# A change to a kernel

A Trainium2 kernel in Tile. Each change is traced through the code before it is run; then its result is given, and at the end why.

## The reference

~~~python
import numpy as np
def setup_inputs():
    return {
        "x": np.random.randn(8192, 8192).astype(np.float32),
        "k": 1,
    }
def reference(x: np.ndarray, k: int) -> np.ndarray:
    return np.rot90(x, k)
import numpy as _np_drawn
_drawn = setup_inputs
def setup_inputs():
    _np_drawn.random.seed(146725708)
    return _drawn()
~~~

## The kernel

This version passes the check below.

~~~python
import copy
import concourse.bass as bass
import concourse.tile as tile
from concourse import mybir
P = 128
R = 1024
T = R // P
W = 4096
G = 4
J = W // (G * P)
CH = G * P
F = G * R
SLOTS = T * J - 1
END = T // 2
H = 2
LAND = 2
OUTS = 3
FEW = 16
LEFT = 4
LINE = 1024
HEAD = 224
def whole_reads(nc):
    for fn in nc.m.functions:
        for block in fn.blocks:
            for n, ins in enumerate(block.instructions):
                if not isinstance(ins, mybir.InstDMACopy):
                    continue
                src = ins.ins[0]
                ap = [list(d) for d in src.ap]
                if len(ap) == 3 and ap[2][0] == 1 and ap[1][0] == ap[2][1]:
                    ap = [ap[0], [1, 1], [1, ap[1][1] * ap[2][1]]]
                    block.instructions[n] = copy.replace(
                        ins,
                        ins=[copy.replace(src, ap=ap)],
                        ant_dge_precooked=False,
                    )
def slot(kk, t, j):
    at = t * J + j if kk % 2 == 0 else J + t + j * T
    return (at + kk // 2 * (J + 1)) % SLOTS
def kernel_body(tc: tile.TileContext, x: bass.AP, k: bass.AP, out: bass.AP):
    nc = tc.nc
    assert k == 1, f"only k=1 supported, got {k}"
    nc.at_finalize(whole_reads)
    N, M = x.shape
    dt = x.dtype
    macros = [(r0, c0) for r0 in range(0, N, R) for c0 in range(0, M, W)]
    KK = len(macros)
    n_out = KK * J
    n_load = KK * T
    assert T == J
    outs = [(kk, range(T), [j]) for kk in range(KK - 1) for j in range(J)]
    wide = T // END
    for t in range(0, T, END):
        for j in range(0, J, wide):
            outs.append((KK - 1, range(t, t + END), range(j, j + wide)))
    assert len(outs) == n_out
    n_few = n_out - J + 2
    kk, ts, js = outs[n_few]
    assert len(js) == 2 and END * P * H * G == F
    blocks = [(j, g * P, P) for j in reversed(js) for g in range(G)]
    few = [[(js[-1], g * P // 2 + h * FEW, P // 2) for g in range(G)] for h in range(H)]
    outs[n_few] = (kk, ts, js, few)
    outs.insert(n_few + 1, (kk, ts, js, [blocks[2 : 2 + G], blocks[2 + G :]]))
    n_out += 1
    def halves(n):
        if len(outs[n]) == 4:
            return outs[n][3]
        blocks = [(j, g * P, P) for j in reversed(outs[n][2]) for g in range(G)]
        return [blocks[: len(blocks) // H], blocks[len(blocks) // H :]]
    order = [(kk, a, b) for kk in range(KK) for a in range(T) for b in range(J)]
    for i, (kk, t, j) in enumerate(order):
        if i >= SLOTS:
            pk, pj, pt = order[i - SLOTS]
            assert slot(kk, t, j) == slot(pk, pt, pj)
    with tc.tile_critical():
        head = nc.alloc_sbuf_tensor("head", [P, HEAD], dt)
        ident, scratch = head[:, :P], head[:, P : P + 1]
        bufs = [nc.alloc_sbuf_tensor(f"buf{i}", [P, F], dt) for i in range(LAND + OUTS)]
        ring = nc.alloc_sbuf_tensor("ring", [P, SLOTS * CH], dt)
        for b in bufs:
            assert nc.lookup_mloc(b).addr % LINE == 0
        ps = [
            nc.alloc_psum_tensor(f"ps{h}", [P, F // H], mybir.dt.float32)
            for h in range(H)
        ]
        s_id = nc.alloc_semaphore("s_id")
        s_land = [nc.alloc_semaphore(f"s_land{i}") for i in range(LAND + OUTS)]
        s_store = [nc.alloc_semaphore(f"s_store{i}") for i in range(LAND + OUTS)]
        s_rev = nc.alloc_semaphore("s_rev")
        s_first = nc.alloc_semaphore("s_first")
        s_half = nc.alloc_semaphore("s_half")
        s_ev = [nc.alloc_semaphore(f"s_ev{h}") for h in range(H)]
        s_few = nc.alloc_semaphore("s_few")
        def load_buf(m):
            if m < T:
                return m % (LAND + OUTS)
            return LAND + 2 if m == T else (m - T - 1) % LAND
        def out_buf(n):
            e = n - (KK * J - J)
            if e < 0:
                return LAND + (n + 1) % OUTS
            ends = [load_buf(n_load - 2)]
            ends += [LAND + (KK * J - J + i + 1) % OUTS for i in range(OUTS)]
            ends += [load_buf(n_load - 1)]
            few = n_few - (KK * J - J)
            if e != few:
                ends.pop(few)
                e -= e > few
            return ends[e % len(ends)]
        def room_for(e, n):
            b = out_buf(n)
            stores = [i for i in range(n) if out_buf(i) == b]
            loads = [i for i in range(n_load) if load_buf(i) == b]
            assert n_few not in stores
            if stores:
                e.wait_ge(s_store[b], 16 * len(stores))
            elif loads:
                e.wait_ge(s_rev, rev[loads[-1], J - 1])
        def evict(n, h):
            parts = halves(n)
            width = parts[h][0][2]
            f = len(parts[h]) * len(outs[n][1]) * P
            return (
                bufs[out_buf(n)][:width, h * F // H : h * F // H + f],
                ps[h][:width, :f],
            )
        pieces, rev = {}, {}
        done = 0
        for m in range(n_load):
            kk, t = divmod(m, T)
            got = []
            if m >= T:
                full = (s_half, H * (m - T + 1))
                first = (s_first, m - T + 2)
            else:
                full = None
                first = (s_first, 1) if t == T - 1 else None
            begin = wide if kk == KK - 1 else 1
            cuts = [0, begin, J - 1, J] if t == T - 1 else [0, J - 1, J]
            if m < T - 1:
                cuts = [0, J]
            for lo, hi in zip(cuts[:-1], cuts[1:]):
                got.append((lo, hi, first if hi == J else full if lo == 0 else None))
                done += 1
                for j in range(lo, hi):
                    rev[m, j] = done
            pieces[m] = got
        def runs(kk, t, lo, hi):
            at = [slot(kk, t, j) for j in range(lo, hi)]
            i = 0
            while i < len(at):
                n = 1
                step = at[i + 1] - at[i] if i + 1 < len(at) else 1
                if step > 0:
                    while i + n < len(at) and at[i + n] - at[i + n - 1] == step:
                        n += 1
                else:
                    step = 1
                yield lo + i, n, at[i], step
                i += n
        def load(e, m):
            r0, c0 = macros[m // T]
            b = load_buf(m)
            e.dma_start(
                out=bufs[b][:], in_=x[r0 + m % T * P : r0 + (m % T + 1) * P, c0 : c0 + W]
            ).then_inc(s_land[b], 16)
        def uses_before(n_or_m, buf):
            return sum(buf(i) == buf(n_or_m) for i in range(n_or_m))
        for m in range(LAND + OUTS):
            load(nc.sync, m)
        with nc.Block() as block:
            @block.gpsimd
            def _(e):
                e.memset(ident, 0.0).then_inc(s_id, 1)
                e.wait_ge(s_id, 1)
                e.affine_select(
                    out=ident,
                    in_=ident,
                    compare_op=mybir.AluOpType.not_equal,
                    fill=1.0,
                    base=0,
                    pattern=[[-1, P]],
                    channel_multiplier=1,
                ).then_inc(s_id, 1)
            @block.sync
            def _(e):
                for m in range(LAND + OUTS, n_load):
                    last = [i for i in range(m) if load_buf(i) == load_buf(m)]
                    e.wait_ge(s_rev, rev[last[-1], J - 1])
                    load(e, m)
                kk, ts, js, _ = outs[n_few]
                b = out_buf(n_few)
                top = M - macros[kk][1] - (js[-1] + 1) * CH
                left = macros[kk][0] + ts[0] * P
                rows = len(ts) * P
                for h in range(H):
                    e.wait_ge(s_ev[h], n_few + 1)
                    for at in (0, 2 * FEW):
                        for d in range(LEFT):
                            first = top + h * FEW + at + d
                            e.dma_start(
                                out=bass.AP(
                                    tensor=out.tensor,
                                    offset=out[first : first + 1, left : left + 1].offset,
                                    ap=[[LEFT * M, FEW // LEFT], [4 * FEW * M, G], [1, rows]],
                                ),
                                in_=bufs[b][
                                    at + d : at + FEW : LEFT, h * F // H : (h + 1) * F // H
                                ].rearrange("m (g f) -> m g f", f=rows),
                            ).then_inc(s_few, 16)
                e.wait_ge(s_few, 16 * 2 * H * LEFT)
                for b in range(LAND + OUTS):
                    n = sum(out_buf(i) == b and i != n_few for i in range(n_out))
                    if n:
                        e.wait_ge(s_store[b], 16 * n)
            @block.vector
            def _(e):
                for m in range(n_load):
                    kk, t = divmod(m, T)
                    b = load_buf(m)
                    a = bufs[b][:].rearrange("p (j c) -> p j c", c=CH)
                    e.wait_ge(s_land[b], 16 * (uses_before(m, load_buf) + 1))
                    for lo, hi, wait in pieces[m]:
                        if wait:
                            e.wait_ge(*wait)
                        for j, n, at, step in runs(kk, t, lo, hi):
                            v = ring[:, at * CH : (at + (n - 1) * step + 1) * CH]
                            i = e.tensor_copy(
                                out=bass.AP(
                                    tensor=v.tensor,
                                    offset=v.offset,
                                    ap=[v.ap[0], [step * CH, n], [1, CH]],
                                ),
                                in_=a[:, j : j + n, ::-1],
                            )
                        i.then_inc(s_rev, 1)
                for n in range(KK * J - J, n_out):
                    room_for(e, n)
                    e.wait_ge(s_half, H * (n + 1))
                    out_v, in_v = evict(n, H - 1)
                    e.tensor_copy(out=out_v, in_=in_v).then_inc(s_ev[H - 1], 1)
            @block.tensor
            def _(e):
                seen = {}
                def wait(sem, n):
                    if seen.get(sem, 0) < n:
                        seen[sem] = n
                        e.wait_ge(sem, n)
                e.wait_ge(s_id, 2)
                for n, (kk, ts, js, *_) in enumerate(outs):
                    parts = halves(n)
                    rows = len(ts) * P
                    def transpose(t, h, b):
                        j, off, width = parts[h][b]
                        if n:
                            wait(s_ev[h], n)
                        wait(s_rev, rev[kk * T + t, j])
                        at = slot(kk, t, j) * CH + off
                        f = b * rows + (t - ts[0]) * P
                        i = e.transpose(
                            ps[h][:width, f : f + P], ring[:, at : at + width], ident
                        )
                        if t == ts[-1] and b == len(parts[h]) - 1:
                            i.then_inc(s_half, 1)
                        elif t == ts[0] and h == H - 1 and b == len(parts[h]) - 1:
                            i.then_inc(s_first, 1)
                    order = [
                        (t, h, b) for h in range(H) for b in range(len(parts[h])) for t in ts
                    ]
                    if js[0] == 0 and kk < KK - 1:
                        order.sort()
                    for t, h, b in order:
                        transpose(t, h, b)
            @block.scalar
            def _(e):
                e.wait_ge(s_id, 2)
                e.copy(scratch, ident[:, :1])
                for n, (kk, ts, js, *_) in enumerate(outs):
                    r0, c0 = macros[kk]
                    parts = halves(n)
                    rows = len(ts) * P
                    b = out_buf(n)
                    room_for(e, n)
                    for h in range(H if kk < KK - 1 else H - 1):
                        e.wait_ge(s_half, H * n + h + 1)
                        out_v, in_v = evict(n, h)
                        e.copy(out_v, in_v).then_inc(s_ev[h], 1)
                    if n == n_few:
                        continue
                    groups = sum(len(part) for part in parts)
                    top = M - c0 - js[0] * CH - groups * P
                    left = r0 + ts[0] * P
                    for h in range(H):
                        e.wait_ge(s_ev[h], n + 1)
                    e.dma_start(
                        out=out[top : top + groups * P, left : left + rows].rearrange(
                            "(g m) f -> m g f", m=P
                        ),
                        in_=bufs[b][:, : groups * rows].rearrange("m (g f) -> m g f", f=rows),
                    ).then_inc(s_store[b], 16)
_INS = ['x', 'k']
_OUTS = [((8192, 8192), 'float32')]
_NUMBERS = {'k': 1}
def kernel(**inputs):
    import numpy as _np
    import concourse.bacc as _bacc
    import concourse.tile as _tile
    from concourse import mybir as _mybir
    from concourse.bass_utils import run_bass_kernel_spmd as _run
    nc = _bacc.Bacc("TRN2", target_bir_lowering=False, num_devices=1)
    arrays, args = {}, []
    for name in _INS:
        if name in _NUMBERS:
            args.append(_NUMBERS[name])
            continue
        a = _np.ascontiguousarray(inputs[name])
        if a.dtype.kind in "iu":
            a = a.astype(_np.int64)
        arrays[f"in_{name}_dram"] = a
        args.append(nc.dram_tensor(f"in_{name}_dram", a.shape, _mybir.dt.from_np(a.dtype), kind="ExternalInput").ap())
    for i, (shape, dtype) in enumerate(_OUTS):
        dt = _mybir.dt.from_np(_np.dtype(dtype))
        args.append(nc.dram_tensor(f"out_{i}_dram", shape, dt, kind="ExternalOutput").ap())
    with _tile.TileContext(nc) as tc:
        kernel_body(tc, *args)
    r = _run(nc, [arrays], core_ids=[0])
    got = tuple(r.results[0][f"out_{i}_dram"] for i in range(len(_OUTS)))
    return got[0]
~~~

## The check

Each version is built for the chip and then run in the instruction-level simulator with its race detector on. The run must end, and the outputs must be finite and agree with the reference within bounds. A version can fail by a data race, a semaphore race, a deadlock, NaN or inf, wrong values, a read of memory that it has not written, or a refusal by the build. The simulator fills memory that was never written with NaN and refuses most reads of bytes that still belong to an earlier tile. Tile gives a tile its slot at its first write; tiles of one tag take their slots in the order in which the code first writes them, while other ready work may be reordered; a deadlock over slots is found when the kernel is built. The race detector takes semaphore waits and drains, with what follows from them, as order. Queue order serves between TensorE's matmuls and transposes, except in the row-tile case below; on another engine it does not order a compute instruction's write after an earlier compute instruction's read, whatever the distance. It also counts as data races, when nothing orders them, two engines on one PSUM bank and 32-partition quadrant, reads included; two matmuls from different row tiles of one tiling mode into one bank and quadrant; and two Pool instructions in which different Q7 cores both read or both write the same 16 partitions, the cores being counted from each operand's start partition. A wait on an engine's compute instruction covers its earlier compute instructions. Most reads of SBUF or PSUM bytes last written under another tensor's name are refused, padding included.

## Change 1, to the kernel above

~~~diff
--- before.py
+++ after.py
@@ -11,12 +11,16 @@
 CH = G * P
 F = G * R
 SLOTS = T * J - 1
+Q = 32
+BY_DVE = 8
+BY_PE = [0, 4]
 END = T // 2
 H = 2
 LAND = 2
 OUTS = 3
 FEW = 16
 LEFT = 4
+FEW_AT = 3
 LINE = 1024
 HEAD = 224
 def whole_reads(nc):
@@ -35,8 +39,7 @@
                         ant_dge_precooked=False,
                     )
 def slot(kk, t, j):
-    at = t * J + j if kk % 2 == 0 else J + t + j * T
-    return (at + kk // 2 * (J + 1)) % SLOTS
+    return t * J + j if kk % 2 == 0 else j * J + t
 def kernel_body(tc: tile.TileContext, x: bass.AP, k: bass.AP, out: bass.AP):
     nc = tc.nc
     assert k == 1, f"only k=1 supported, got {k}"
@@ -54,24 +57,31 @@
         for j in range(0, J, wide):
             outs.append((KK - 1, range(t, t + END), range(j, j + wide)))
     assert len(outs) == n_out
-    n_few = n_out - J + 2
-    kk, ts, js = outs[n_few]
+    outs = [(*o, [(j, g * P, P) for j in reversed(o[2]) for g in range(G)]) for o in outs]
+    n_few = n_out - FEW_AT
+    kk, ts, js, blocks = outs[n_few]
     assert len(js) == 2 and END * P * H * G == F
-    blocks = [(j, g * P, P) for j in reversed(js) for g in range(G)]
-    few = [[(js[-1], g * P // 2 + h * FEW, P // 2) for g in range(G)] for h in range(H)]
+    few = [(js[-1], g * P // 2 + h * FEW, P // 2) for h in range(H) for g in range(G)]
     outs[n_few] = (kk, ts, js, few)
-    outs.insert(n_few + 1, (kk, ts, js, [blocks[2 : 2 + G], blocks[2 + G :]]))
+    outs.insert(n_few + 1, (kk, ts, js, blocks[2:]))
     n_out += 1
-    def halves(n):
-        if len(outs[n]) == 4:
-            return outs[n][3]
-        blocks = [(j, g * P, P) for j in reversed(outs[n][2]) for g in range(G)]
-        return [blocks[: len(blocks) // H], blocks[len(blocks) // H :]]
-    order = [(kk, a, b) for kk in range(KK) for a in range(T) for b in range(J)]
-    for i, (kk, t, j) in enumerate(order):
-        if i >= SLOTS:
-            pk, pj, pt = order[i - SLOTS]
-            assert slot(kk, t, j) == slot(pk, pt, pj)
+    def in_quadrants(kk, j):
+        return kk < KK - 1 and j not in BY_PE
+    moved = [in_quadrants(kk, js[0]) for kk, _, js, _ in outs]
+    parts, seen = {}, 0
+    for n, (kk, ts, js, blocks) in enumerate(outs):
+        if moved[n]:
+            continue
+        end = len(blocks) * len(ts) * P
+        ends = [F // H, F - CH, F] if kk < KK - 1 else [F // H, end]
+        parts[n] = []
+        for i, (lo, hi) in enumerate(zip([0, *ends], ends)):
+            parts[n].append((seen, i % H, lo, hi))
+            seen += 1
+    def moved_until(n):
+        return sum(moved[: n + 1])
+    def turned_until(n):
+        return sum(len(parts[i]) for i in range(n + 1) if i in parts)
     with tc.tile_critical():
         head = nc.alloc_sbuf_tensor("head", [P, HEAD], dt)
         ident, scratch = head[:, :P], head[:, P : P + 1]
@@ -83,13 +93,15 @@
             nc.alloc_psum_tensor(f"ps{h}", [P, F // H], mybir.dt.float32)
             for h in range(H)
         ]
+        corner = ps[1][:, F // H - CH :]
         s_id = nc.alloc_semaphore("s_id")
         s_land = [nc.alloc_semaphore(f"s_land{i}") for i in range(LAND + OUTS)]
         s_store = [nc.alloc_semaphore(f"s_store{i}") for i in range(LAND + OUTS)]
         s_rev = nc.alloc_semaphore("s_rev")
-        s_first = nc.alloc_semaphore("s_first")
         s_half = nc.alloc_semaphore("s_half")
-        s_ev = [nc.alloc_semaphore(f"s_ev{h}") for h in range(H)]
+        s_ev = nc.alloc_semaphore("s_ev")
+        s_dve = nc.alloc_semaphore("s_dve")
+        s_act = nc.alloc_semaphore("s_act")
         s_few = nc.alloc_semaphore("s_few")
         def load_buf(m):
             if m < T:
@@ -102,10 +114,6 @@
             ends = [load_buf(n_load - 2)]
             ends += [LAND + (KK * J - J + i + 1) % OUTS for i in range(OUTS)]
             ends += [load_buf(n_load - 1)]
-            few = n_few - (KK * J - J)
-            if e != few:
-                ends.pop(few)
-                e -= e > few
             return ends[e % len(ends)]
         def room_for(e, n):
             b = out_buf(n)
@@ -116,48 +124,75 @@
                 e.wait_ge(s_store[b], 16 * len(stores))
             elif loads:
                 e.wait_ge(s_rev, rev[loads[-1], J - 1])
-        def evict(n, h):
-            parts = halves(n)
-            width = parts[h][0][2]
-            f = len(parts[h]) * len(outs[n][1]) * P
-            return (
-                bufs[out_buf(n)][:width, h * F // H : h * F // H + f],
-                ps[h][:width, :f],
-            )
+        def neighbours(js):
+            cuts = [i for i in range(1, len(js)) if js[i] != js[i - 1] + 1]
+            return [js[lo:hi] for lo, hi in zip([0, *cuts], [*cuts, len(js)])]
         pieces, rev = {}, {}
         done = 0
         for m in range(n_load):
             kk, t = divmod(m, T)
-            got = []
-            if m >= T:
-                full = (s_half, H * (m - T + 1))
-                first = (s_first, m - T + 2)
+            by_pe = list(range(J)) if kk == KK - 1 else BY_PE
+            rest = [j for j in range(J) if j not in by_pe]
+            if t < T - 1:
+                got = [js for js in (by_pe, rest) if js]
             else:
-                full = None
-                first = (s_first, 1) if t == T - 1 else None
-            begin = wide if kk == KK - 1 else 1
-            cuts = [0, begin, J - 1, J] if t == T - 1 else [0, J - 1, J]
-            if m < T - 1:
-                cuts = [0, J]
-            for lo, hi in zip(cuts[:-1], cuts[1:]):
-                got.append((lo, hi, first if hi == J else full if lo == 0 else None))
+                if kk == KK - 1:
+                    got = [by_pe[:wide], by_pe[wide:-1], by_pe[-1:]]
+                else:
+                    got = [by_pe[:1], *neighbours(rest[:-1]), by_pe[1:], rest[-1:]]
+            assert sorted(j for js in got for j in js) == list(range(J))
+            pieces[m] = got
+            for js in got:
                 done += 1
-                for j in range(lo, hi):
+                for j in js:
                     rev[m, j] = done
-            pieces[m] = got
-        def runs(kk, t, lo, hi):
-            at = [slot(kk, t, j) for j in range(lo, hi)]
-            i = 0
-            while i < len(at):
-                n = 1
-                step = at[i + 1] - at[i] if i + 1 < len(at) else 1
-                if step > 0:
-                    while i + n < len(at) and at[i + n] - at[i + n - 1] == step:
-                        n += 1
-                else:
-                    step = 1
-                yield lo + i, n, at[i], step
-                i += n
+        def spaced(js):
+            step = js[1] - js[0] if len(js) > 1 else 1
+            n = 1
+            while n < len(js) and js[n] - js[n - 1] == step:
+                n += 1
+            if n == len(js):
+                return js[0], [[step, n]]
+            far = js[n] - js[0]
+            assert js == [js[0] + i * far + s * step for i in range(len(js) // n) for s in range(n)]
+            return js[0], [[far, len(js) // n], [step, n]]
+        def at(v, first, dims):
+            return bass.AP(
+                tensor=v.tensor, offset=v[:, first : first + 1].offset, ap=[v.ap[0], *dims]
+            )
+        def landed(b, js):
+            j, dims = spaced(js)
+            return at(
+                bufs[b][:], (j + 1) * CH - 1, [*([s * CH, n] for s, n in dims), [-1, CH]]
+            )
+        def chunk(kk, t, js):
+            if (t, js[0]) == (T - 1, J - 1):
+                if kk < KK - 1:
+                    return at(corner, 0, [[CH, 1], [1, CH]])
+                return at(ring[:], 0, [[CH, 1], [1, CH]])
+            s, dims = spaced([slot(kk, t, j) for j in js])
+            assert max(slot(kk, t, j) for j in js) < SLOTS
+            return at(ring[:], s * CH, [*([d * CH, n] for d, n in dims), [1, CH]])
+        def moves(n, share):
+            kk, ts, (j,), _ = outs[n]
+            rows = len(ts) * P
+            cut = T - 1 if j == J - 1 else T
+            s, ((step, _),) = spaced([slot(kk, t, j) for t in ts[:cut]])
+            for lo, hi, v, first in ((0, cut, ring[:], s * CH), (cut, T, corner, 0)):
+                for a, q in share if lo < hi else []:
+                    yield (
+                        at(
+                            bufs[out_buf(n)][q * Q : q * Q + Q, :],
+                            lo * P + a * Q,
+                            [[P, hi - lo], [rows, G], [1, Q]],
+                        ),
+                        at(
+                            v[a * Q : a * Q + Q, :],
+                            first + q * Q,
+                            [[step * CH, hi - lo], [P, G], [1, Q]],
+                        ),
+                    )
+        pairs = [(a, q) for a in range(P // Q) for q in range(P // Q)]
         def load(e, m):
             r0, c0 = macros[m // T]
             b = load_buf(m)
@@ -194,7 +229,7 @@
                 left = macros[kk][0] + ts[0] * P
                 rows = len(ts) * P
                 for h in range(H):
-                    e.wait_ge(s_ev[h], n_few + 1)
+                    e.wait_ge(s_ev, parts[n_few][h][0] + 1)
                     for at in (0, 2 * FEW):
                         for d in range(LEFT):
                             first = top + h * FEW + at + d
@@ -218,27 +253,25 @@
                 for m in range(n_load):
                     kk, t = divmod(m, T)
                     b = load_buf(m)
-                    a = bufs[b][:].rearrange("p (j c) -> p j c", c=CH)
+                    n = m - T
+                    if n >= 0 and moved[n]:
+                        room_for(e, n)
+                        e.wait_ge(s_rev, rev[n // J * T + T - 1, n % J])
+                        for to, of in moves(n, pairs[:BY_DVE]):
+                            i = e.tensor_copy(out=to, in_=of)
+                        i.then_inc(s_dve, 1)
                     e.wait_ge(s_land[b], 16 * (uses_before(m, load_buf) + 1))
-                    for lo, hi, wait in pieces[m]:
-                        if wait:
-                            e.wait_ge(*wait)
-                        for j, n, at, step in runs(kk, t, lo, hi):
-                            v = ring[:, at * CH : (at + (n - 1) * step + 1) * CH]
-                            i = e.tensor_copy(
-                                out=bass.AP(
-                                    tensor=v.tensor,
-                                    offset=v.offset,
-                                    ap=[v.ap[0], [step * CH, n], [1, CH]],
-                                ),
-                                in_=a[:, j : j + n, ::-1],
-                            )
-                        i.then_inc(s_rev, 1)
-                for n in range(KK * J - J, n_out):
-                    room_for(e, n)
-                    e.wait_ge(s_half, H * (n + 1))
-                    out_v, in_v = evict(n, H - 1)
-                    e.tensor_copy(out=out_v, in_=in_v).then_inc(s_ev[H - 1], 1)
+                    if n >= 0:
+                        if moved[n]:
+                            e.wait_ge(s_dve, moved_until(n))
+                            e.wait_ge(s_act, moved_until(n))
+                        else:
+                            e.wait_ge(s_half, turned_until(n))
+                    for js in pieces[m]:
+                        if (m, js[0]) == (n_load - 1, J - 1):
+                            e.wait_ge(s_half, turned_until(KK * J - J))
+                        turn = e.transpose if in_quadrants(kk, js[0]) else e.tensor_copy
+                        turn(out=chunk(kk, t, js), in_=landed(b, js)).then_inc(s_rev, 1)
             @block.tensor
             def _(e):
                 seen = {}
@@ -247,51 +280,65 @@
                         seen[sem] = n
                         e.wait_ge(sem, n)
                 e.wait_ge(s_id, 2)
-                for n, (kk, ts, js, *_) in enumerate(outs):
-                    parts = halves(n)
+                used = {}
+                for n, (kk, ts, js, blocks) in enumerate(outs):
+                    if moved[n]:
+                        continue
                     rows = len(ts) * P
-                    def transpose(t, h, b):
-                        j, off, width = parts[h][b]
-                        if n:
-                            wait(s_ev[h], n)
-                        wait(s_rev, rev[kk * T + t, j])
-                        at = slot(kk, t, j) * CH + off
-                        f = b * rows + (t - ts[0]) * P
-                        i = e.transpose(
-                            ps[h][:width, f : f + P], ring[:, at : at + width], ident
-                        )
-                        if t == ts[-1] and b == len(parts[h]) - 1:
-                            i.then_inc(s_half, 1)
-                        elif t == ts[0] and h == H - 1 and b == len(parts[h]) - 1:
-                            i.then_inc(s_first, 1)
+                    if n == KK * J - J:
+                        wait(s_act, moved_until(n))
+                        wait(s_dve, moved_until(n))
                     order = [
-                        (t, h, b) for h in range(H) for b in range(len(parts[h])) for t in ts
+                        (part, f) for part in parts[n] for f in range(part[2], part[3], P)
                     ]
                     if js[0] == 0 and kk < KK - 1:
-                        order.sort()
-                    for t, h, b in order:
-                        transpose(t, h, b)
+                        late = parts[n][-1]
+                        order.sort(key=lambda o: (o[0] == late, o[1] % rows, o[1]))
+                    last = dict(order)
+                    for part, f in order:
+                        _, h, lo, _ = part
+                        j, off, width = blocks[f // rows]
+                        t = ts[f % rows // P]
+                        if used.get(h, part) != part:
+                            wait(s_ev, used[h][0] + 1)
+                        wait(s_rev, rev[kk * T + t, j])
+                        i = e.transpose(
+                            ps[h][:width, f - lo : f - lo + P],
+                            chunk(kk, t, [j])[:, 0, off : off + width],
+                            ident,
+                        )
+                        if f == last[part]:
+                            i.then_inc(s_half, 1)
+                            used[h] = part
             @block.scalar
             def _(e):
                 e.wait_ge(s_id, 2)
                 e.copy(scratch, ident[:, :1])
-                for n, (kk, ts, js, *_) in enumerate(outs):
+                for n, (kk, ts, js, blocks) in enumerate(outs):
                     r0, c0 = macros[kk]
-                    parts = halves(n)
                     rows = len(ts) * P
                     b = out_buf(n)
                     room_for(e, n)
-                    for h in range(H if kk < KK - 1 else H - 1):
-                        e.wait_ge(s_half, H * n + h + 1)
-                        out_v, in_v = evict(n, h)
-                        e.copy(out_v, in_v).then_inc(s_ev[h], 1)
-                    if n == n_few:
-                        continue
-                    groups = sum(len(part) for part in parts)
+                    if moved[n]:
+                        e.wait_ge(s_rev, rev[kk * T + T - 1, js[0]])
+                        for to, of in moves(n, pairs[BY_DVE:]):
+                            i = e.copy(to, of)
+                        i.then_inc(s_act, 1)
+                        e.wait_ge(s_act, moved_until(n))
+                        e.wait_ge(s_dve, moved_until(n))
+                    else:
+                        for k, h, lo, hi in parts[n]:
+                            width = blocks[0][2]
+                            e.wait_ge(s_half, k + 1)
+                            e.copy(
+                                bufs[b][:width, lo:hi], ps[h][:width, : hi - lo]
+                            ).then_inc(s_ev, 1)
+                        if n == n_few:
+                            continue
+                        e.wait_ge(s_ev, turned_until(n))
+                    groups = len(blocks)
                     top = M - c0 - js[0] * CH - groups * P
                     left = r0 + ts[0] * P
-                    for h in range(H):
-                        e.wait_ge(s_ev[h], n + 1)
                     e.dma_start(
                         out=out[top : top + groups * P, left : left + rows].rearrange(
                             "(g m) f -> m g f", m=P
~~~

### Trace

1. The hunks, in order (T=J=8, CH=512, F=4096, KK=16, SLOTS=63).
- Constants `Q=32`, `BY_DVE=8`, `BY_PE=[0,4]`, `FEW_AT=3` are added.
- `slot` becomes `t*8+j` for even kk and `j*8+t` for odd kk.
- `outs` carries blocks, `n_few` moves from 122 to 125, and `moved` and `parts` replace `halves`.
- `corner` is `ps[1][:, 1536:]`. `s_first` goes, `s_ev` becomes one semaphore, `s_dve` and `s_act` are new.
- `out_buf` loses the pop. `pieces`, `landed`, `chunk` and `moves` replace `evict` and `runs`.
- Sync: new `s_ev` threshold for the few stores.
- Vector: quadrant moves, `e.transpose` into `ring` or `corner`, tail evictions removed.
- Tensor: only unmoved outputs, in `parts`.
- Scalar: its share of the moves and all evictions.

2. Is a slot overwritten before it is read? Load (kk,t) with odd kk writes `j*8+t`, which held (kk-1, row j, column t). Output n=m-8 reads exactly those, and even kk mirrors this. For m=8, n=0 is unmoved: `wait_ge(s_half, turned_until(0))` waits for 3, all transposes of output 0. For m=9, n=1 is moved: it waits `s_dve>=1` and `s_act>=1`, which covers VectorE's own reads and ScalarE's. Slot 63 arises only at (7,7), which `chunk` diverts. At t=7 of a macro with kk<15 the pieces are [0],[1,2,3],[5,6],[4],[7], so j=7 stands alone and the `< SLOTS` assert holds.

3. The last macro: (15,7,7) goes to ring slot 0, which holds (15,0,0). Only output 120 (t 0..3, j 0..1) reads that. `wait_ge(s_half, turned_until(KK * J - J))` precedes the write, and the later PE read waits `rev[127,7]`.

4. PSUM banks. Each `ps[h]` is 8 KiB, four banks, and `corner` is the fourth bank of `ps[1]`. For kk<15 the parts are 0..2048 on `ps[0]`, 2048..3584 on `ps[1]` (three banks), and 3584..4096 on `ps[0]`, so neither PE nor an eviction touches the corner. Can VectorE and ScalarE collide when reading it? `pairs[:8]` has a=0,1 and `pairs[8:]` has a=2,3, and the source is `v[a * Q : a * Q + Q, :]`. The Trainium skill, PSUM — Partial Sum Buffer, states that two engines on different quadrants of one bank ran clean. The next corner write (m=15) follows `s_dve` and `s_act` at `moved_until(7)`=6. ScalarE's corner read follows `s_rev >= rev[kk*8+7, 7]`, and VectorE's has the same wait. In macro 15, PE writes all of `ps[1]`, after `wait(s_act, 90)` and `wait(s_dve, 90)` at n=120.

5. PE order for j=0. The sort runs t-major over parts 0 and 1, with part 2 last. At t=7 the offsets are 896, 1920 (last of part 0) and 2944 (last of part 1), so `s_half` rises in order 1, 2, 3, matching `wait_ge(s_half, k + 1)`. Part 2 finds `used[0]` equal to part 0 and waits `s_ev>=1` before it reuses `ps[0]`. Output 4 has parts 3, 4, 5: part 3 waits `s_ev>=3`, part 4 waits `s_ev>=2`. Only ScalarE increments `s_ev`, and only PE increments `s_half`.

6. Values of the moved path. The Trainium skill, VectorE: DVE Perf Modes, describes the transpose as independent 32×32 blocks. With src the reversed landing tile, chunk[32a+i, 128g+32q+u] = src[32a+u, 128g+32q+i]. The PE path gives buf[m, g, 128t+p] = src[p, 128g+m]. With m=32q+i and p=32a+u the two agree. `moves` reads partition 32a+i at column `first+q*Q+g*P+u` and writes partition 32q+i at `t*P+a*Q+g*rows+u`. The 16 pairs cover the buffer once. For j=7, `cut`=7 takes t 0..6 from `ring` and t=7 from `corner` at column 896. `spaced([1,2,3,5,6,7])` gives [[4,2],[1,3]], and odd-kk slots give [[32,2],[8,3]], so the shapes match.

7. Operands. The largest step is 32×512=16384 elements, below the 32768 that overflows the step field. Partitions come from dim 0 in every `at`. The corner write is fp32, a 4-byte dtype, as VectorE writes to PSUM require. The Trainium skill lists the VectorE transpose as SBUF to SBUF in its table of paths. Whether a PSUM destination, a reversed source or three free dims is refused, the Trainium skill does not say, and the builder's lines are not printed. This stays open as a risk, with no fault shown. SBUF allocations are unchanged.

8. Output buffers. n=0, 1, 2 use buffers 3, 4, 2. `room_for(e, 1)` waits `rev[8,7]`, since load 8 sits in buffer 4. VectorE reaches it at m=9, after m=8, so it does not block itself. n=3 waits `s_store[3]>=16` on both engines. The store of a moved output follows `s_act` and `s_dve` at `moved_until(n)`, and the store of an unmoved one follows `s_ev >= turned_until(n)`. Sync's reload waits `rev[last, 7]`, and j=7 lies in the last piece of every load.

9. The tail. `ends` is [1,3,4,2,0], so n=120..128 use buffers 1,3,4,2,0,1,3,4,2. n=120 waits `rev[126,7]` and n=124 waits `rev[127,7]`. n=125 reuses buffer 1 after `s_store[1]>=16`. Nothing later uses buffer 1, so `n_few not in stores` holds. Output 125 has js 2..3, eight blocks of width 64 and rows=512, in two parts of 2048, with h outermost as Sync reads them. Sync waits `parts[125][h][0]+1`, the eviction of that half. Output 126 has six blocks, parts 0..2048 and 2048..3072, and `groups`=6 sets `top` 256 rows lower. The removed vector loop carried `room_for`, `s_half` and `s_ev[1]`, and ScalarE now does all three itself.

10. Is there a cycle? VectorE at m=n+8 needs store n-3 and `s_act` for n. ScalarE at n needs reversals of the earlier macro and `s_dve` for n, which VectorE posts before its own `s_act` wait. Output 8 needs `rev[15,0]`, and m=15 needs only output 7. The last piece of m=127 needs PE's output 120, which needs `rev[123, ·]`, the evictions of output 116 and both move counters at 90. VectorE raised `s_dve` to 90 at the top of m=127. Every wait points backwards.

11. Weighing. No race, cycle, unwritten read or index fault turned up. The riskiest new access is the corner bank, written by VectorE and read by two engines. The quadrant split in `pairs`, `wait_ge(s_act, moved_until(n))` and the two waits at n=120 close it. The remaining risk is a refusal of `e.transpose` with its PSUM destination or reversed multi-dim source, which the printed lines do not decide. The version is expected to pass.

Verdict before the run: it passes the check (chance of passing: 72 in 100).

### Result

The version passed the check.

## Why change 1 passed

A near version failed with a data race:

~~~text
RaceCondition: Single-core race (core 0)
WRITE(ring) without proper synchronization with prior op READ(ring) which is DVE instruction #22, but this WRITE is only synchronized with DVE instructions through #21.
Prior Instruction I-376 : DVE TensorCopy wait:S[s_rev]>=21 out=[dt.float32@buf4_set:[[4096, 32], [128, 8], [1024, 4], [1, 32]]] in=[dt.float32@ring_set+512:[[32256, 32], [4096, 8], [128, 4], [1, 32]]] 
Current Instruction I-386 : DVE TensorCopy wait:S[s_act]>=1 out=[dt.float32@ring_set+512:[[32256, 128], [16384, 2], [1, 512]]] in=[dt.float32@buf0_set+511:[[4096, 128], [2048, 2], [-1, 512]]]  update:S[s_rev]++1
~~~

From that version to this one:

~~~diff
--- before.py
+++ after.py
@@ -193,5 +193,5 @@
                         ),
                     )
-        pairs = [(a, q) for q in range(P // Q) for a in range(P // Q)]
+        pairs = [(a, q) for a in range(P // Q) for q in range(P // Q)]
         def load(e, m):
             r0, c0 = macros[m // T]
@@ -257,4 +257,5 @@
                     if n >= 0 and moved[n]:
                         room_for(e, n)
+                        e.wait_ge(s_rev, rev[n // J * T + T - 1, n % J])
                         for to, of in moves(n, pairs[:BY_DVE]):
                             i = e.tensor_copy(out=to, in_=of)
@@ -263,4 +264,5 @@
                     if n >= 0:
                         if moved[n]:
+                            e.wait_ge(s_dve, moved_until(n))
                             e.wait_ge(s_act, moved_until(n))
                         else:
~~~

The `ring` slots are now read by VectorE itself, in `moves`, and overwritten by VectorE in the same trip. In the starting kernel only TensorE read `ring`, and `s_half` and `s_first` guarded the overwrite.

At m=9, n=1 is moved. Eight copies read slots 1, 9, … 57 into buffer 4. The next piece, js=[0,4] with kk=1 and t=1, writes slots 1 and 33 from buffer 0. `e.wait_ge(s_dve, moved_until(n))` orders the two: it waits for the last of the eight copies, which covers the earlier ones.

The near version lacks that line, and its message names this pair. I-376 reads `ring_set+512` with step 4096, and I-386 writes `ring_set+512` with step 16384, waiting only on `s_act>=1`. That wait covers ScalarE's reads and, through its `room_for`, VectorE's work up to `rev[8,7]` = 14+5+2 = 21. The read is #22.

The deciding rule is the check's own, and the message applies it: off TensorE, queue order does not order a compute instruction's write after an earlier compute instruction's read. The Trainium skill, VectorE: DVE Perf Modes, reports stale data for a same-engine read after a write. It does not report this write-after-read case, so harm on a chip is not shown. The pass shows that the build accepts `e.transpose` into `corner`; behaviour on a chip was not run.

The trace in hindsight. Step 2 decided it: at m=9 it found `s_dve>=1` covering VectorE's own reads of `ring`, the wait whose absence the near version's race shows. Step 11 ranked the corner bank as riskiest and left this wait out of its closing lines.

One phrase is false. Step 10 says "m=15 needs only output 7", but `room_for(e, 7)` also waits `s_store[4]>=32`, the stores of outputs 1 and 4. That wait points backwards, so no cycle follows.

Step 7 rested on builder lines that are not printed. The result settles it for build and simulator: the PSUM destination and the reversed source with three free dims are accepted.

To carry over. When a change makes VectorE or ScalarE both read a reused buffer and overwrite it later, check that a wait or an explicit drain puts the overwrite after that engine's own reads, and that it comes after the other readers as well.
